# A change to a kernel

A Trainium2 kernel in Tile. Each change is traced through the code before it is run; then its result is given, and at the end why.

## The inputs

From the reference program:

~~~python
D_MODEL = 1024
BATCH = 1
SEQ = 256
DEPTH = 1
MEM_LEN = 256
HEAD_DIM = 64
N_HEADS = D_MODEL // HEAD_DIM
N_KV_GROUPS = 4
HEADS_PER_GROUP = N_HEADS // N_KV_GROUPS
CMP_BLOCK = 32
CMP_STRIDE = 16
SEL_BLOCK = 64
SEL_TOP_N = 16
WINDOW = 512
Q_BLOCK = 128
SEL_Q_CHUNK = 16
CONV_CH = D_MODEL
CONV_WIDTH = 31
X_HEADS = 4
X_HEAD_DIM = D_MODEL // X_HEADS
D_FF = int(math.ceil(8 * D_MODEL / 3 / 256)) * 256
REL_BUCKETS = 32
REL_MAX_DIST = 128
EPS = 1e-6
SPLIT_SIZES = (
    2 * CONV_CH,
    N_HEADS * HEAD_DIM,
    N_KV_GROUPS * HEAD_DIM,
    N_KV_GROUPS * HEAD_DIM,
    N_KV_GROUPS * HEAD_DIM,
    N_KV_GROUPS * HEAD_DIM,
    N_KV_GROUPS * HEAD_DIM,
    N_KV_GROUPS * HEAD_DIM,
    3 * N_HEADS,
    D_MODEL,
    D_MODEL,
)
N_IN = sum(SPLIT_SIZES)
SPLIT_POINTS = tuple(int(v) for v in np.cumsum(SPLIT_SIZES)[:-1])
D_MIX = D_MODEL
D_A = D_MIX // 2
D_B = D_MIX - D_A
A_GROUPS = 8
A_GROUP_DIM = D_A // A_GROUPS
CHUNK = 128
B_HEADS = 8
N_KEYS = 128
def setup_inputs(seed=0):
    out = dict(first_inputs(seed))
    for name, value in second_inputs(seed + 1).items():
        if name != "x":
            out[name + "_2"] = value
    return out
def setup_inputs(seed=0):
    import zlib
    import numpy as np
    out = dict(_drawn_inputs(seed))
    spreads = {}
    factors = {'norm_mix_g': 3.104,
     'conv_ln_g': 2.726,
     'norm_x_g': 6.649,
     'ln_v_g_2': 10.55,
     'ln_v_b_2': 9.861,
     'b_spatial_2': 10.412,
     'out_norm_a_g_2': 10.774,
     'out_norm_b_g_2': 10.305,
     'norm2_g_2': 9.936,
     'final_norm_g_2': 8.178,
     'conv_dw_b': 3.234,
     'conv_ln_b': 4.726,
     'norm_ffn_g': 4.305}
    for name, (base, spread) in spreads.items():
        noise = np.random.default_rng([zlib.crc32(name.encode()), seed]).standard_normal(out[name].shape)
        drawn = base * np.exp(spread * noise) if base else spread * noise
        out[name] = __import__('jax').numpy.asarray(drawn.astype(out[name].dtype))
    for name, factor in factors.items():
        out[name] = (out[name] * factor).astype(out[name].dtype)
    return out
~~~

## The kernel

This version passes the check below. Parts that the changes do not touch are left out, as marked.

~~~python
import math
from collections import deque
from contextlib import ExitStack
import numpy as np
import concourse.bass as bass
import concourse.tile as tile
from concourse import mybir
from concourse._compat import with_exitstack
from concourse.masks import make_identity
F32 = mybir.dt.float32
F32R = mybir.dt.float32r
U32 = mybir.dt.uint32
BF16 = mybir.dt.bfloat16
ACTF = mybir.ActivationFunctionType
# ... lines 15 to 17 left out
P = 128
S = 256
D = 1024
KK = D // P
DFF = 2816
EPS = 1e-6
NEG = -1e30
CW = 31
# ... lines 26 to 28 left out
class Stream:
    def __init__(self, nc, raws, pairs, chunks, plain):
        self.nc, self.free, self.pairs, self.chunks, self.plain = nc, list(raws), pairs, chunks, plain
# ... lines 32 to 38 stand in the diff
            buf = self.free.pop(0)
            n = src.shape[1]
            self.nc.sync.dma_start(out=buf[:, 0:n], in_=src)
            self.raw.append((buf, n))
            self.n_loaded += 1
    def release(self, buf):
        if buf is self.retired:
            self.retired = None
        else:
            self.free.append(buf)
# ... lines 49 to 54 left out
    def split(self, upto):
        while self.n_split < min(upto, len(self.chunks)):
            self.load()
            buf, n = self.raw.popleft()
# ... lines 59 to 65 stand in the diff
                hi, lo = (t[:, 0:n] for t in pair)
                self.nc.scalar.copy(out=hi, in_=raw)
                self.nc.vector.tensor_tensor(out=lo, in0=raw, in1=hi.bitcast(F32), op=ALU.subtract)
                self.parts.append((hi, lo))
                self.release(buf)
# ... lines 71 to 77 stand in the diff
        self.ahead += 1
    def drop_pair(self, pair):
        self.pairs = [p for p in self.pairs if p is not pair]
        self.ahead -= 1
    def flush(self):
        late, self.late = self.late, []
        for f in late:
            f()
    def defer(self, f):
        self.late.append(f)
    def next(self, name, ahead=None):
        assert self.chunks[self.n_used][0] == name, (self.chunks[self.n_used][0], name)
        self.split(self.n_used + 1 + (self.ahead if ahead is None else ahead))
        self.n_used += 1
        self.flush()
        return self.parts.popleft()
def drive(g):
    return next(g, "end") != "end"
@with_exitstack
def tile_model(ctx: ExitStack, tc: tile.TileContext, I: dict, out: bass.AP, dbg=None):
    nc = tc.nc
    V, A, T = nc.vector, nc.scalar, nc.tensor
    ctx.enter_context(tc.manual_schedule())
    bg = deque()
    def run_bg(budget):
        while bg and budget > 0:
            cost, f = bg.popleft()
            f()
            budget -= cost
# ... lines 107 to 112 left out
    const = ctx.enter_context(tc.tile_pool(name="const", bufs=1))
    xnt_p = ctx.enter_context(tc.tile_pool(name="xnt", bufs=1))
# ... lines 115 to 118 left out
    def listed(*names):
        for nm in names:
            if isinstance(nm, tuple):
                nm, at = nm
                chunks.append((nm, I[nm][at]))
            elif len(I[nm].shape) == 2:
# ... lines 125 to 135 stand in the diff
    raws = fixed(const, 3, F32, "raw")
    dense = ctx.enter_context(ExitStack())
    par = dense.enter_context(tc.tile_pool(name="par", bufs=1))
    st = Stream(nc, raws, list(zip(his, los)), chunks, ("mem", "cmp_w1"))
    def mm_tile():
        return ps_mm.tile([P, 512], F32, tag="mm", name="mm")
    def tp_tile():
        return ps_tp.tile([P, 512], F32, tag="tp", name="tp")
    ident = const.tile([P, P], F32, name="ident")
    make_identity(nc, ident)
    expo = const.tile([P, 2], F32, name="expo")
    nc.gpsimd.memset(expo, -0.5)
    x_dram = tc.dram_tile([P, 2, D], F32, name="x_dram")
    def split3(hi, lo, src):
        A.copy(out=hi, in_=src)
        V.tensor_tensor(out=lo, in0=src, in1=hi.bitcast(F32), op=ALU.subtract)
# ... lines 152 to 173 left out
    def cols2(name, ah, al, evac, ahead=None):
        w = st.next(name, ahead)
        ps = mm_tile()
        form2(ps[:, 0:S], w, ah, al, 0)
        yield
        form2(ps[:, S:2 * S], w, ah, al, 1)
        st.defer(lambda: evac(ps))
        yield
    def cols1(name, ah, al, evac):
        pp = [mm_tile(), mm_tile()]
        for c in range(2):
            w = st.next(name)
            for tt in range(2):
                form1(pp[tt], w, ah, al, 4 * c, 4, tt, 0, 512, c == 0, c == 1)
                if c == 1:
                    st.defer(lambda tt=tt: evac(tt, pp[tt]))
                yield
# ... lines 191 to 197 stand in the diff
            for tt in range(2):
                for hf in range(2):
# ... lines 200 to 203 left out
        for tt in range(2):
            for hf in range(2):
# ... lines 206 to 220 stand in the diff
    def rms_scale(pool, dst, src, width, gain):
        junk = pool.tile([P, D], BF16, tag="junk", bufs=1, name="junk")
        ss = pool.tile([P, 1], F32, tag="ss", name="ss")
        A.activation(out=junk[:, 0:width], in_=src, func=ACTF.Square, accum_out=ss)
        rstd_of(ss, ss, 1.0 / width, 1)
        V.scalar_tensor_tensor(out=dst, in0=src, scalar=ss, in1=gain, op0=ALU.mult, op1=ALU.mult)
    def transpose_split(src, hh, hl, tt, by=None):
# ... lines 228 to 240 left out
    res = dense.enter_context(tc.tile_pool(name="res", bufs=1))
    ht_p = dense.enter_context(tc.tile_pool(name="ht", bufs=1))
    wk = dense.enter_context(tc.tile_pool(name="wk", bufs=2))
    def x_tile():
# ... lines 245 to 251 stand in the diff
        return t
    def new_ht():
        hh = ht_p.tile([P, KK, S], F32R, tag="hh", name="hh")
# ... lines 255 to 261 stand in the diff
            c = slice(hf * 512, (hf + 1) * 512)
# ... lines 263 to 283 stand in the diff
    cbias = m1.tile([P, 2, 16, 16], F32, name="cbias")
# ... lines 285 to 301 stand in the diff
    brev = []
    for n, tag in enumerate(("cacc", "qT")):
# ... lines 304 to 309 stand in the diff
    for n, nm in enumerate(("conv_dw_b", "conv_ln_g", "conv_ln_b")):
        nc.gpsimd.dma_start(out=cvec[:, n, :], in_=I[nm])
# ... lines 312 to 317 left out
    cw2 = m1.tile([64, 2, 64], F32, name="cw2")
    nc.gpsimd.dma_start(out=cw2, in_=I["cmp_w2"])
# ... lines 320 to 357 stand in the diff
    def conv_tap(j, w):
        V.scalar_tensor_tensor(out=cacc[:, j, :], in0=vpad[:, j, w:w + S], scalar=dww[:, j, w:w + 1],
# ... lines 360 to 366 stand in the diff
                for w in range(CW):
                    for i in (j - 1, j):
                        bg.append((0.4, (lambda i=i: conv_first(i)) if w == 0 else (lambda i=i, w=w: conv_tap(i, w))))
# ... lines 370 to 375 stand in the diff
    nsa = res.tile([P, 2, D], F32, tag="x", name="nsa")
    nsah = nsa.rearrange("p t (h d) -> p t h d", h=16)
    zkv = m1.tile([P, 2, 4, S], F32, tag="ynew", name="zkv")
# ... lines 379 to 385 stand in the diff
                nc.gpsimd.dma_start(out=zkv[0:64, n, g, :], in_=src)
                nc.gpsimd.dma_start(out=zkv[64:P, n, g, 0:S - 1], in_=src[:, 1:S])
        return evac
    for n in range(2):
        all_of(cols2("w_c", hh, hl, z_evac(n)), 1.2)
    qT = m1.tile([P, 8, S], F32, tag="qT", name="qT")
# ... lines 392 to 397 stand in the diff
    nc.gpsimd.memset(zs, 0.0)
    cw1 = st.next("cmp_w1").rearrange("p (n l e) -> p n l e", n=2, l=16)
    def compress():
# ... lines 401 to 410 left out
        w2d = m2.tile([P, 4, P], F32, tag="pT", name="w2d")[0:64, 0, :].rearrange("p (a d) -> p a d", a=2)
        V.tensor_copy(out=w2d, in_=bc(cw2[:, 0:1, :], [64, 2, 64]))
        ps = tp_tile()
        T.matmul(out=ps[:, 0:64], lhsT=w2d.rearrange("p a d -> p (a d)"),
                 rhs=zs[:, 0, :, :].rearrange("p g n -> p (g n)"), start=True, stop=True)
        V.tensor_copy(out=kcT.rearrange("p g n -> p (g n)"), in_=ps[:, 0:64])
        for hf in range(2):
            zr = m2.tile([P, 4, P], F32, tag="pT", name="zr")[0:64, 0, :].rearrange("p (h n) -> p h n", h=8)
# ... lines 419 to 422 left out
            V.tensor_tensor(out=vbd[:, hf, :, :], in0=bc(ps[:, 0:64].unsqueeze(1), [P, 8, 64]),
                            in1=bc(bd16.unsqueeze(2), [P, 8, 64]), op=ALU.mult)
# ... lines 425 to 438 stand in the diff
                            in1=cbias[:, tt].rearrange("p (g e r) n -> p g e (r n)", g=2, e=2)[:, :, e], op=ALU.add)
        mx = m2.tile([P, 16], F32, tag="cmx", name="cmx")
        V.tensor_reduce(out=mx, in_=sc, axis=AX.X, op=ALU.max)
        V.tensor_tensor(out=sc, in0=sc, in1=bc(mx.unsqueeze(2), [P, 16, 16]), op=ALU.subtract)
        A.activation(out=sc, in_=sc, func=ACTF.Exp)
# ... lines 444 to 447 left out
        V.tensor_reduce(out=sm, in_=sc, axis=AX.X, op=ALU.add)
        V.tensor_scalar(out=sm, in0=sm, scalar1=1e-30, scalar2=None, op0=ALU.max)
        V.reciprocal(out=sm, in_=sm)
# ... lines 451 to 464 stand in the diff
    vsw = m1.tile([P, 2, 2, S], F32, name="vsw")
    cp = compress()
    for _ in cols1("w_v", hh, hl, lambda tt, ps: A.copy(out=vsw[:, tt, :, :].rearrange("p b n -> p (b n)"), in_=ps)):
# ... lines 468 to 471 left out
    for tt in range(2):
        ps = mm_tile()
# ... lines 474 to 479 left out
        A.activation(out=gate[:, tt, :], in_=ps[:, 0:48], func=ACTF.Sigmoid)
# ... lines 481 to 483 left out
    def attention():
        jobs = [(g, tt, r) for g in range(4) for tt in (1, 0) for r in range(4)]
        state = {}
        def scores(job):
# ... lines 488 to 492 left out
                     rhs=ksw[po:po + 64, g // 2, :, 0:n], start=True, stop=True)
            if r == 0:
# ... lines 495 to 501 stand in the diff
                                       op0=ALU.add, op1=ALU.min, accum_out=mx[:, br:br + 1])
                A.activation(out=pr[:, br, 0:n], in_=sn[:, br, 0:n], func=ACTF.Exp, scale=-1.0,
                             bias=mx[:, br:br + 1], accum_out=state["sums"][:, r, br:br + 1])
            return job, pr, state["sums"]
        def transposed(job, pr, sums):
            g, tt, r = job
            nk = tt + 1
            tps = tp_tile()
            for br in range(2):
                for c in range(nk):
                    o = (br * nk + c) * P
                    T.transpose(out=tps[:, o:o + P], in_=pr[:, br, c * P:(c + 1) * P], identity=ident)
            pT = m2.tile([P, 4, P], F32, tag="pT", name="pT").rearrange("p c q -> p (c q)")[:, 0:2 * nk * P]
            A.copy(out=pT, in_=tps[:, 0:2 * nk * P])
            return job, pT.rearrange("p (b c q) -> p b c q", b=2, c=nk), sums
        def values(job, pv, sums):
# ... lines 518 to 526 left out
            if r == 3:
# ... lines 528 to 531 left out
                tmp = m2.tile([P, 4, 2, 64], F32, tag="sn", name="pvs")
                V.tensor_tensor(out=tmp.rearrange("p h b d -> p (h b) d"), in0=acc.rearrange("p h b d -> p (h b) d"),
                                in1=bc(cf.rearrange("p h b -> p (h b)").unsqueeze(2), [P, 8, 64]), op=ALU.mult)
# ... lines 535 to 571 stand in the diff
    gens = [cols1("w_g", hh, hl, gate_evac(n)) for n in range(2)]
    mps = tp_tile()
    mm3(mps[:, 0:S], [(ones_c, cacc[:, j, :]) for j in range(KK)])
    V.tensor_tensor(out=cacc, in0=cacc, in1=bc(mps[:, 0:S].unsqueeze(1), [P, KK, S]), op=ALU.subtract)
    A.activation(out=sq, in_=cacc, func=ACTF.Square)
    all_of(gens[0])
    vps = tp_tile()
    for tt in range(2):
# ... lines 580 to 591 stand in the diff
    ch = m1.tile([P, KK, S], F32R, tag="vpad", name="ch")
    cl = m1.tile([P, KK, S], F32R, tag="qT", name="cl")
# ... lines 594 to 597 left out
    def conv_evac(tt, hf, ps):
        c = slice(hf * 512, (hf + 1) * 512)
# ... lines 600 to 607 stand in the diff
    mix.close()
    ext = dense.enter_context(tc.tile_pool(name="ext", bufs=1))
# ... lines 610 to 612 left out
    xa1 = xat.enter_context(tc.tile_pool(name="xa1", bufs=1))
    xa2 = xat.enter_context(tc.tile_pool(name="xa2", bufs=2))
# ... lines 615 to 621 stand in the diff
    ol_ = xa1.tile([P, KK, S], F32R, name="xol")
    xq = {}
    def x_query(h):
        w = st.next("xq_w")
        ps = tp_tile()
# ... lines 627 to 629 left out
        A.activation(out=t.rearrange("p c t -> p (c t)"), in_=ps, func=ACTF.Copy, scale=1.0 / 16)
# ... lines 631 to 633 left out
        ps = tp_tile()
        sv = ps.rearrange("p (t m) -> p t m", t=2)
        for tt in range(2):
            mm3(sv[:, tt, :], [(q[:, c, tt * P:(tt + 1) * P], xk[:, 2 * h + c, :]) for c in range(2)])
        mx = xa2.tile([P, 2], F32, tag="xmx", name="xmx")
        V.tensor_reduce(out=mx, in_=sv, axis=AX.X, op=ALU.max, negate=True)
        pr = xa2.tile([P, 2, S], F32, tag="xpr", name="xpr")
        sm = xa2.tile([P, 2], F32, tag="xsm", name="xsm")
        for tt in range(2):
            A.activation(out=pr[:, tt, :], in_=sv[:, tt, :], func=ACTF.Exp, bias=mx[:, tt:tt + 1], accum_out=sm[:, tt:tt + 1])
        V.reciprocal(out=sm, in_=sm)
        for tt in range(2):
# ... lines 646 to 648 left out
        tps = tp_tile()
        tv = tps.rearrange("p (c t q) -> p c t q", c=2, t=2)
        for tt in range(2):
            for c in range(2):
                T.transpose(out=tv[:, c, tt, :], in_=pr[:, tt, c * P:(c + 1) * P], identity=ident)
        pT = xa2.tile([P, 2, S], F32, tag="xpT", name="xpT")
        A.copy(out=pT.rearrange("p c q -> p (c q)"), in_=tps)
        return pT
    def x_values(h, pT):
        ops = tp_tile()
# ... lines 659 to 662 left out
    xo = [[mm_tile() for _ in range(2)] for _ in range(2)]
    def x_out(c):
        w = st.next("xo_w")
        for tt in range(2):
# ... lines 667 to 670 left out
    for h in range(4):
        pr = x_scores(h)
# ... lines 673 to 676 left out
        pT = x_transposed(pr)
        x_values(h, pT)
# ... lines 679 to 689 stand in the diff
    f1 = ffn.enter_context(tc.tile_pool(name="f1", bufs=1))
    f2 = ffn.enter_context(tc.tile_pool(name="f2", bufs=2))
    fh = f1.tile([P, DFF // P, S], F32R, name="fh")
    fl_ = f1.tile([P, DFF // P, S], F32R, name="fl")
    def ffn_evac(j):
        def evac(ps):
            hid = f2.tile([P, S], F32, tag="hid", name="hid")
            A.activation(out=hid, in_=ps[:, 0:S], func=ACTF.Silu)
            V.tensor_tensor(out=hid, in0=hid, in1=ps[:, S:2 * S], op=ALU.mult)
            split3(fh[:, j, :], fl_[:, j, :], hid)
# ... lines 700 to 702 left out
    g_f = f1.tile([P, D], F32, name="g_f")
    A.dma_start(out=g_f, in_=I["final_norm_g"].partition_broadcast(P))
# ... lines 705 to 720 stand in the diff
    s1 = b2.enter_context(tc.tile_pool(name="s1", bufs=1))
    s2 = b2.enter_context(tc.tile_pool(name="s2", bufs=2))
    mixo = s1.tile([P, 2, D], F32, name="mixo")
# ... lines 724 to 731 left out
    gv512 = s1.tile([P, 4, 512], F32, name="gv512")
    for n, nm in enumerate(("ln_v_g_2", "ln_v_b_2", "out_norm_a_g_2", "out_norm_b_g_2")):
        nc.gpsimd.dma_start(out=gv512[:, n, :], in_=I[nm].partition_broadcast(P))
    dqT = res.tile([P, 2, 4, S], F32, tag="xk", name="dqT")
# ... lines 736 to 741 stand in the diff
            A.activation(out=src.rearrange("p h a d -> p (h a d)"), in_=ps, func=ACTF.Copy, scale=0.125 if n == 0 else 1.0)
            dst = s2.tile([P, 8, 2, 32], F32, tag="rdst", name="rdst")
# ... lines 744 to 765 left out
        for _ in cols1("w_qkv_2", hh, hl, rope_evac(n)):
# ... lines 767 to 770 left out
    for _ in cols1("w_qkv_2", hh, hl, lambda tt, ps: A.copy(out=dv[:, tt, :], in_=ps)):
# ... lines 772 to 776 left out
    def dilated():
        jobs = [(tt, h) for tt in range(2) for h in range(8)]
# ... lines 779 to 794 left out
        def transposed(job, pr, sums):
            tps = tp_tile()
            for c in range(2):
                T.transpose(out=tps[:, c * P:(c + 1) * P], in_=pr[:, c * P:(c + 1) * P], identity=ident)
            pT = s2.tile([P, 2, P], F32, tag="dpT", name="dpT")
            A.copy(out=pT.rearrange("p c q -> p (c q)"), in_=tps[:, 0:256])
            return job, pT, sums
        def values(job, pT, sums):
            tt, h = job
            if h == 0:
                state["pv"] = ps_pv.tile([P, 8, 64], F32, tag="pv", name="pv")
            mm3(state["pv"][:, h, :], [(pT[:, c, :], dv[:, c, h * 64:(h + 1) * 64]) for c in range(2)])
            if h == 7:
                V.reciprocal(out=sums, in_=sums)
                V.tensor_tensor(out=bout[:, tt, :].rearrange("p (h d) -> p h d", h=8), in0=state["pv"],
                                in1=bc(sums.unsqueeze(2), [P, 8, 64]), op=ALU.mult)
                rms_scale(wk, mixo[:, tt, 512:], bout[:, tt, :], 512, gv512[:, 3, :])
        p1 = p2 = None
        for job in jobs + [None, None]:
            p0 = scores(job) if job else None
            q1 = transposed(*p1) if p1 else None
            if p2:
# ... lines 817 to 838 stand in the diff
            pv = ps.rearrange("p (g n d) -> p g n d", g=4, n=2)
            for g in range(4):
                gg = 4 * c + g
                T.matmul(out=pv[:, g, :, :], lhsT=wsT[:, gg, :], rhs=vn[:, :, gg * 64:(gg + 1) * 64], start=True, stop=True)
            for tt in range(2):
# ... lines 844 to 860 stand in the diff
    for tt in range(2):
        transpose_split(mixo[:, tt, :], yh, yl, tt)
    xnh = xnt_p.tile([P, 2, KK, S], F32R, tag="xnt", name="xnt")
# ... lines 864 to 870 stand in the diff
    dense.close()
    peer = ctx.enter_context(tc.tile_pool(name="peer", bufs=1))
    skT = peer.tile([P, 2, P], F32, name="skT")
    A.dma_start(out=skT, in_=I["sub_keys_2"])
    iota_f = peer.tile([P, P], F32, name="iota_f")
    A.dma_start(out=iota_f, in_=I["c_iota"])
# ... lines 877 to 903 left out
        def evac(ps):
            qts[h] = scr2[:, 6144 + (h % 2) * 512:6144 + (h % 2 + 1) * 512]
            A.copy(out=qts[h], in_=ps)
# ... lines 907 to 910 left out
        for tt in range(2):
# ... lines 912 to 914 left out
        def evac():
            A.copy(out=sco[:, :, h, :, :], in_=sps.rearrange("p (t a k) -> p t a k", t=2, a=2))
            to_dbg(f"s{h}", sco[:, :, h, :, :])
            for tt in range(2):
                for a in range(2):
                    topk(v16[:, tt, h, a, :], i16u[:, tt, h, a, :], sco[:, tt, h, a, :], 0.26)
        st.defer(evac)
    for h in range(8):
        for n, _ in enumerate(cols2("w_query_2", xh, xl, query_evac(h))):
# ... lines 924 to 967 left out
        V.tensor_tensor(out=s_[:, 0], in0=bc(iota_f.unsqueeze(1), [P, 4, P]),
                        in1=bc(idxT[:, 0, t0:t0 + 4].unsqueeze(2), [P, 4, P]), op=ALU.is_equal)
# ... lines 970 to 978 left out
        ps = tp_tile()
# ... lines 980 to 985 left out
        V.tensor_tensor(out=o[:, :, 0:there], in0=o[:, :, 0:there], in1=pv[:, :, 0:there], op=ALU.mult)
# ... lines 987 to 989 left out
        def evac():
            pv = ps.rearrange("p (i t) -> p i t", i=2)
            o = act[:, 2 * c:2 * c + 2, :]
            if n_t == 0:
                A.activation(out=o.rearrange("p i t -> p (i t)"), in_=ps, func=ACTF.Gelu_apprx_tanh)
                return
            if n_t < S:
                A.activation(out=o[:, :, n_t:], in_=pv[:, :, n_t:], func=ACTF.Gelu_apprx_tanh)
            A.activation(out=pv[:, :, 0:n_t], in_=pv[:, :, 0:n_t], func=ACTF.Gelu_apprx_tanh)
            V.tensor_tensor(out=o[:, :, 0:n_t], in0=o[:, :, 0:n_t], in1=pv[:, :, 0:n_t], op=ALU.mult)
# ... lines 1000 to 1007 left out
        for b, ps in [(b, weigh_products(b)) for b in todo]:
            weigh_act(b, ps, 2 * c)
        weighed = made
        ps = mm_tile()
# ... lines 1012 to 1045 left out
    wring = xnt_p.tile([P, 4, 2, 2, S], F32R, tag="xnt", name="wring")
    pp = [[mm_tile() for _ in range(2)] for _ in range(2)]
# ... lines 1048 to 1056 left out
        for tt in range(2):
# ... lines 1058 to 1062 left out
    junk = fin[:, 3072:4096]
    ss = fin[:, 4096:4098]
    nc.gpsimd.dma_start(out=x2, in_=x_dram)
    nc.gpsimd.dma_start(out=gf, in_=I["final_norm_g_2"].partition_broadcast(P))
    for tt in range(2):
        for hf in range(2):
            o = x2[:, tt, hf * 512:(hf + 1) * 512]
            V.tensor_tensor(out=o, in0=o, in1=pp[tt][hf], op=ALU.add)
        A.activation(out=junk, in_=x2[:, tt, :], func=ACTF.Square, accum_out=ss[:, tt:tt + 1])
        rstd_of(ss[:, tt:tt + 1], ss[:, tt:tt + 1], 1.0 / D, 1)
        V.scalar_tensor_tensor(out=x2[:, tt, :], in0=x2[:, tt, :], scalar=ss[:, tt:tt + 1], in1=gf, op0=ALU.mult, op1=ALU.mult)
# ... lines 1074 to 1102 left out
        "c_neg": np.tile(np.where(dist < 0, NEG, 0.0).astype(f), (16, 1)),
# ... lines 1104 to 1114 left out
    u, q, kc, vc, ks, vs, kw, vw, gates, g_conv, g_attn = [w[:, s:e] for s, e in zip(cut[:-1], cut[1:])]
# ... lines 1116 to 1160 left out
    for nm in ("norm_mix_g", "norm_x_g", "norm_ffn_g", "norm1_g_2", "norm2_g_2", "ln_v_g_2", "ln_v_b_2",
               "out_norm_a_g_2", "out_norm_b_g_2"):
# ... lines 1163 to 1178 left out
~~~

## The check

Each version is built for the chip and then run in the instruction-level simulator with its race detector on. The run must end, and the outputs must be finite and agree with the reference within bounds. A version can fail by a data race, a semaphore race, a deadlock, NaN or inf, wrong values, a read of memory that it has not written, or a refusal by the build. The simulator fills memory that was never written with NaN and refuses most reads of bytes that still belong to an earlier tile. Tile gives a tile its slot at its first write; tiles of one tag take their slots in the order in which the code first writes them, while other ready work may be reordered; a deadlock over slots is found when the kernel is built.

## Change 1, to the kernel above

~~~diff
--- before.py
+++ after.py
@@ -32,7 +32,7 @@
         self.n_loaded = self.n_split = self.n_used = 0
         self.raw, self.parts, self.late = deque(), deque(), []
         self.ahead = len(pairs) - 1
-        self.kept = self.retired = None
+        self.kept, self.retired = deque(), None
     def load(self):
         while self.free and self.n_loaded < len(self.chunks):
             src = self.chunks[self.n_loaded][1]
@@ -59,7 +59,7 @@
             raw = buf[:, 0:n]
             if self.chunks[self.n_split][0] in self.plain:
                 self.parts.append(raw)
-                self.kept = buf
+                self.kept.append(buf)
             else:
                 pair = self.pairs.pop(0)
                 self.pairs.append(pair)
@@ -71,7 +71,7 @@
                 self.load()
             self.n_split += 1
     def give_back(self):
-        self.release(self.kept)
+        self.release(self.kept.popleft())
         self.load()
     def add_pair(self, pair):
         self.pairs.insert(0, pair)
@@ -125,11 +125,11 @@
                 chunks.append((nm, I[nm]))
             else:
                 chunks.extend((nm, I[nm][c]) for c in range(I[nm].shape[0]))
-    listed("mem", ("xkv_k", 0), ("xkv_k", 1), "w_u", "w_k", "w_c", "w_q", "cmp_w1", "w_v", "w_gates",
-           "xkv_v", ("w_g", 4), ("w_g", 5), ("w_g", 6), ("w_g", 7),
-           ("w_g", 0), ("w_g", 1), ("w_g", 2), ("w_g", 3), "conv_pw_w", ("xkv_k", 2), "w_out", ("xkv_k", 3),
-           "xq_w", "xo_w",
-           "ffn_in_w", "ffn_out_w", "w_qkv_2", "w_uv_2", "w_out_2", "w_query_2", "expert_u_2", "expert_v_2")
+    listed("w_u", "w_k", "w_c", "w_q", "mem", "cmp_w1", "w_v", "w_gates",
+           ("xkv_k", 0), ("xkv_k", 1), ("xkv_k", 2), "xkv_v", ("w_g", 4), ("w_g", 5), ("w_g", 6), ("w_g", 7),
+           ("w_g", 0), ("w_g", 1), ("w_g", 2), ("w_g", 3), "conv_pw_w", "w_out", ("xkv_k", 3),
+           "xq_w", "xo_w", "ffn_in_w", "ffn_out_w", ("w_uv_2", 0), ("w_uv_2", 1), "w_qkv_2", ("w_uv_2", 2), ("w_uv_2", 3),
+           "w_out_2", "w_query_2", "expert_u_2", "expert_v_2")
     def fixed(pool, n, dt, name):
         return [pool.tile([P, CF], dt, name=f"{name}{k}") for k in range(n)]
     his, los = fixed(const, 2, F32R, "hi"), fixed(const, 2, F32R, "lo")
@@ -191,7 +191,22 @@
     def all_of(g, budget=0.0):
         for _ in g:
             run_bg(budget)
-    def rows_c(name, n_chunks, ah, al, evac, done=None, mid=None):
+    def finish(pp, evac, root=None, turn=None, mid=None):
+        for tt in range(2):
+            for hf in range(2):
+                evac(tt, hf, pp[tt][hf])
+            if root is not None:
+                root(tt)
+            if tt == 0 and st.ahead < 2:
+                st.split(st.n_used + 1)
+        if mid is not None:
+            mid()
+        if turn is not None:
+            turn(0)
+            turn(1)
+        st.split(st.n_used + st.ahead)
+        st.flush()
+    def rows_c(name, n_chunks, ah, al, **ends):
         pp = [[mm_tile() for _ in range(2)] for _ in range(2)]
         for c in range(n_chunks - 2):
             w = st.next(name)
@@ -206,15 +221,7 @@
                 form1(pp[tt][hf], w0, ah, al, 2 * c, 2, tt, hf * 512, 512, c == 0, False)
             for hf in range(2):
                 form1(pp[tt][hf], w1, ah, al, 2 * c + 2, 2, tt, hf * 512, 512, False, True)
-        for tt in range(2):
-            for hf in range(2):
-                evac(tt, hf, pp[tt][hf])
-            if done is not None:
-                done(tt)
-            if mid is not None and tt == 0:
-                mid()
-        st.split(st.n_used + 1)
-        st.flush()
+        finish(pp, **ends)
     def rstd_of(dst, ss, scale, n):
         V.tensor_scalar(out=dst, in0=ss, scalar1=scale, scalar2=EPS, op0=ALU.mult, op1=ALU.add)
         nc.gpsimd.tensor_tensor(out=dst, in0=dst, in1=bc(expo[:, 0:1], [P, n]), op=ALU.pow)
@@ -245,7 +252,8 @@
         return res.tile([P, 2, D], F32, tag="x", name="x")
     x = x_tile()
     for tt in range(2):
-        A.dma_start(out=x[:, tt, :], in_=I["x"][tt * P:(tt + 1) * P, :])
+        nc.sync.dma_start(out=x[:, tt, :], in_=I["x"][tt * P:(tt + 1) * P, :])
+    st.load()
     def gain_tile(name):
         t = par.tile([P, D], F32, tag="gain", bufs=1, name="gain")
         A.dma_start(out=t, in_=I[name].partition_broadcast(P))
@@ -255,7 +263,7 @@
         hl = ht_p.tile([P, KK, S], F32R, tag="hl", name="hl")
         return hh, hl
     def norm_steps(src, gain, hh, hl, xg):
-        ss = {}
+        ss, dg = {}, {}
         def half(tt, hf):
             if hf == 0:
                 ss[tt] = wk.tile([P, 2], F32, tag="ss2", name="ss2")
@@ -263,21 +271,22 @@
             junk = wk.tile([P, 512], BF16, tag="junk2", name="junk2")
             A.activation(out=junk, in_=src[:, tt, c], func=ACTF.Square, accum_out=ss[tt][:, hf:hf + 1])
             V.tensor_tensor(out=xg[:, tt, c], in0=src[:, tt, c], in1=gain[:, c], op=ALU.mult)
-        def done(tt):
+        def root(tt):
             r = wk.tile([P, 1], F32, tag="rs1", name="rs1")
             V.tensor_scalar(out=r, in0=ss[tt][:, 0:1], scalar1=ss[tt][:, 1:2], scalar2=D * EPS, op0=ALU.add, op1=ALU.add)
             nc.gpsimd.tensor_tensor(out=r, in0=r, in1=expo[:, 0:1], op=ALU.pow)
-            dg = wk.tile([P, P], F32, tag="diag", name="diag")
-            V.tensor_scalar(out=dg, in0=ident, scalar1=r, scalar2=32.0, op0=ALU.mult, op1=ALU.mult)
-            transpose_split(xg[:, tt, :], hh, hl, tt, by=dg)
-        return half, done
+            dg[tt] = wk.tile([P, P], F32, tag="diag", name="diag")
+            V.tensor_scalar(out=dg[tt], in0=ident, scalar1=r, scalar2=32.0, op0=ALU.mult, op1=ALU.mult)
+        def turn(tt):
+            transpose_split(xg[:, tt, :], hh, hl, tt, by=dg[tt])
+        return half, root, turn
     def residual_norm(x, gain, hh, hl, xg):
-        half, done = norm_steps(x, gain, hh, hl, xg)
+        half, root, turn = norm_steps(x, gain, hh, hl, xg)
         def evac(tt, hf, ps):
             o = x[:, tt, hf * 512:(hf + 1) * 512]
             V.tensor_tensor(out=o, in0=o, in1=ps, op=ALU.add)
             half(tt, hf)
-        return evac, done
+        return dict(evac=evac, root=root, turn=turn)
     mix = dense.enter_context(ExitStack())
     m1 = mix.enter_context(tc.tile_pool(name="m1", bufs=1))
     bias = m1.tile([P, 16, S], F32, tag="bias", name="bias")
@@ -285,17 +294,25 @@
     early = ExitStack()
     e1 = early.enter_context(tc.tile_pool(name="e1", bufs=1))
     rb = e1.tile([32, 16], F32, name="rb")
-    nc.gpsimd.dma_start(out=rb, in_=I["rel_bias"])
     oneh = e1.tile([32, 512], F32, name="oneh")
-    nc.gpsimd.dma_start(out=oneh, in_=I["c_bucket"])
     brow = e1.tile([16, 512], F32, name="brow")
-    nc.gpsimd.dma_start(out=brow, in_=I["c_neg"])
     flip = e1.tile([P, P], F32, name="flip")
-    nc.gpsimd.dma_start(out=flip, in_=I["c_flip"])
-    st.split(1)
+    gain = gain_tile("norm_mix_g")
+    for t, nm in ((rb, "rel_bias"), (oneh, "c_bucket"), (brow, "c_neg"), (flip, "c_flip")):
+        A.dma_start(out=t, in_=I[nm])
+    hh, hl = new_ht()
+    xg = m1.tile([P, 2, D], F32, tag="ynew", name="xg")
+    half, root, turn = norm_steps(x, gain, hh, hl, xg)
+    for tt in range(2):
+        half(tt, 0)
+        half(tt, 1)
+        root(tt)
     b_ps = tp_tile()
     T.matmul(out=b_ps[0:16, :], lhsT=rb, rhs=oneh, start=True, stop=True)
     V.tensor_tensor(out=brow, in0=b_ps[0:16, :], in1=brow, op=ALU.add)
+    turn(0)
+    turn(1)
+    st.split(1)
     b_dram = tc.dram_tile([16, 512], F32, name="b_dram")
     nc.gpsimd.dma_start(out=b_dram, in_=brow)
     b_ap = b_dram[:, :]
@@ -304,6 +321,8 @@
         t = m1.tile([P, 8, S], F32, tag=tag, name="brev")
         nc.gpsimd.dma_start(out=t, in_=bass.AP(tensor=b_ap.tensor, offset=b_ap.offset + n * 8 * 512, ap=[[1, P], [512, 8], [1, S]]))
         brev.append(t)
+    vpad = m1.tile([P, KK, CW - 1 + S], F32, tag="vpad", name="vpad")
+    nc.gpsimd.memset(vpad[:, :, 0:CW - 1], 0.0)
     dww = m1.tile([P, KK, CW], F32, name="dww")
     nc.gpsimd.dma_start(out=dww, in_=I["conv_dw_w"])
     cvec = m1.tile([P, 3, KK], F32, name="cvec")
@@ -320,38 +339,12 @@
     ones_c = m1.tile([P, P], F32, name="ones_c")
     nc.gpsimd.memset(ones_c, 1.0 / D)
     nc.gpsimd.memset(cbias, NEG)
-    hh, hl = new_ht()
-    xg = m1.tile([P, 2, D], F32, tag="ynew", name="xg")
-    half, done = norm_steps(x, gain_tile("norm_mix_g"), hh, hl, xg)
-    for tt in range(2):
-        half(tt, 0)
-        half(tt, 1)
-        done(tt)
-    memhl = xnt_p.tile([P, 2, KK, S], F32R, tag="xnt", name="memhl")
-    memh, meml = memhl[:, 0], memhl[:, 1]
-    xk = res.tile([P, 8, S], F32, tag="xk", name="xk")
-    xv = res.tile([P, 2, D], F32, tag="xv", name="xv")
-    split3(memh, meml, st.next("mem", 0).rearrange("p (k t) -> p k t", k=KK))
-    st.give_back()
-    def mem_keys(c, ahead=None):
-        return cols2("xkv_k", memh, meml,
-                     lambda ps: A.copy(out=xk[:, 2 * c:2 * c + 2, :].rearrange("p c t -> p (c t)"), in_=ps), ahead)
-    def mem_values_evac(n):
-        return lambda tt, ps: A.copy(out=xv[:, tt, n * 512:(n + 1) * 512], in_=ps)
-    all_of(mem_keys(0))
-    for n in range(2):
+    def bias_flip(n):
         for c in range(4):
             ps = tp_tile()
             T.matmul(out=ps, lhsT=flip, rhs=brev[n][:, 2 * c:2 * c + 2, :].rearrange("p h k -> p (h k)"), start=True, stop=True)
             A.copy(out=bias[:, 8 * n + 2 * c:8 * n + 2 * c + 2, :].rearrange("p h k -> p (h k)"), in_=ps)
-    nc.gpsimd.tensor_copy(out=cbias[:, 0, :, 0:7], in_=bias[:, :, 159::16])
-    nc.gpsimd.tensor_copy(out=cbias[:, 1, :, 0:15], in_=bias[:, :, 31::16])
-    early.close()
-    m2 = mix.enter_context(tc.tile_pool(name="m2", bufs=2))
-    all_of(mem_keys(1))
-    vpad = m1.tile([P, KK, CW - 1 + S], F32, tag="vpad", name="vpad")
-    nc.gpsimd.memset(vpad[:, :, 0:CW - 1], 0.0)
-    cacc = m1.tile([P, KK, S], F32, tag="cacc", name="cacc")
+    cacc = None
     def conv_first(j):
         V.tensor_scalar(out=cacc[:, j, :], in0=vpad[:, j, 0:S], scalar1=dww[:, j, 0:1],
                         scalar2=cvec[:, 0, j:j + 1], op0=ALU.mult, op1=ALU.add)
@@ -360,7 +353,7 @@
                                in1=cacc[:, j, :], op0=ALU.mult, op1=ALU.add)
     def glu_evac(j):
         def evac(ps):
-            sg = m2.tile([P, 2 * S], F32, tag="sn", name="sg")[:, 0:S]
+            sg = wk.tile([P, S], F32, tag="sg", name="sg")
             A.activation(out=sg, in_=ps[:, S:2 * S], func=ACTF.Sigmoid)
             V.tensor_tensor(out=vpad[:, j, CW - 1:], in0=ps[:, 0:S], in1=sg, op=ALU.mult)
             if j % 2:
@@ -370,6 +363,14 @@
         return evac
     for j in range(KK):
         all_of(cols2("w_u", hh, hl, glu_evac(j)), 1.2)
+        if j == 1:
+            bias_flip(0)
+            bias_flip(1)
+            nc.gpsimd.tensor_copy(out=cbias[:, 0, :, 0:7], in_=bias[:, :, 159::16])
+            nc.gpsimd.tensor_copy(out=cbias[:, 1, :, 0:15], in_=bias[:, :, 31::16])
+            early.close()
+            m2 = mix.enter_context(tc.tile_pool(name="m2", bufs=2))
+            cacc = m1.tile([P, KK, S], F32, tag="cacc", name="cacc")
     ksw = m1.tile([P, 2, 2, S], F32, name="ksw")
     for br in range(2):
         all_of(cols2("w_k", hh, hl, lambda ps, br=br: A.copy(out=ksw[:, :, br, :], in_=ps.rearrange("p (g t) -> p g t", g=2))), 1.2)
@@ -379,7 +380,7 @@
     nc.gpsimd.memset(zkv[64:P, :, :, S - 1:S], 0.0)
     def z_evac(n):
         def evac(ps):
-            kc = m2.tile([P, 2, S], F32, tag="pr", name="kc")
+            kc = m2.tile([P, 2, S], F32, tag="pr", bufs=3, name="kc")
             A.copy(out=kc.rearrange("p g t -> p (g t)"), in_=ps)
             for g in range(4):
                 src = kc[(g % 2) * 64:(g % 2) * 64 + 64, g // 2, :]
@@ -392,6 +393,17 @@
     for c in range(4):
         all_of(cols2("w_q", hh, hl, lambda ps, c=c: A.activation(
             out=qT[:, 2 * c:2 * c + 2, :].rearrange("p c t -> p (c t)"), in_=ps, func=ACTF.Copy, scale=0.125)), 1.2)
+    memhl = xnt_p.tile([P, 2, KK, S], F32R, tag="xnt", name="memhl")
+    memh, meml = memhl[:, 0], memhl[:, 1]
+    xk = res.tile([P, 8, S], F32, tag="xk", name="xk")
+    xv = res.tile([P, 2, D], F32, tag="xv", name="xv")
+    split3(memh, meml, st.next("mem").rearrange("p (k t) -> p k t", k=KK))
+    st.give_back()
+    def mem_keys(c, ahead=None):
+        return cols2("xkv_k", memh, meml,
+                     lambda ps: A.copy(out=xk[:, 2 * c:2 * c + 2, :].rearrange("p c t -> p (c t)"), in_=ps), ahead)
+    def mem_values_evac(n):
+        return lambda tt, ps: A.copy(out=xv[:, tt, n * 512:(n + 1) * 512], in_=ps)
     kcT = m1.tile([P, 4, 16], F32, name="kcT")
     vbd = m1.tile([P, 2, 8, 64], F32, name="vbd")
     zs = m1.tile([64, 2, 4, 16], F32, name="zs")
@@ -425,14 +437,14 @@
         yield
     gate = m1.tile([P, 2, 48], F32, name="gate")
     def cmp_attention(tt):
-        pss = [tp_tile(), tp_tile()]
+        pss = [mm_tile(), mm_tile()]
         for h in range(16):
             g, r = h // 4, h % 4
             po = (g % 2) * 64
             o = ((g // 2) * 4 + r) * 16
             T.matmul(out=pss[g % 2][:, o:o + 16], lhsT=qT[po:po + 64, (g // 2) * 4 + r, tt * P:(tt + 1) * P],
                      rhs=kcT[po:po + 64, g, :], start=True, stop=True)
-        sc = m2.tile([P, 512], F32, tag="sn", name="csc")[:, 0:256].rearrange("p (h n) -> p h n", h=16)
+        sc = m2.tile([P, 16, 16], F32, tag="csc", name="csc")
         for e in range(2):
             V.tensor_tensor(out=sc.rearrange("p (g e r) n -> p g e (r n)", g=2, e=2)[:, :, e],
                             in0=pss[e][:, 0:128].rearrange("p (g m) -> p g m", g=2),
@@ -451,14 +463,14 @@
         V.tensor_tensor(out=sm, in0=sm, in1=gate[:, tt, 0:16], op=ALU.mult)
         V.tensor_tensor(out=sc, in0=sc, in1=bc(sm.unsqueeze(2), [P, 16, 16]), op=ALU.mult)
         yield
-        tps = tp_tile()
+        tps = mm_tile()
         for hf in range(2):
             T.transpose(out=tps[:, hf * P:(hf + 1) * P], in_=sc[:, 8 * hf:8 * hf + 8, :].rearrange("p h n -> p (h n)"), identity=ident)
-        pT = m2.tile([P, 4, P], F32, tag="pT", name="cpT")[:, 0:2, :]
+        pT = m2.tile([P, 2, P], F32, tag="cpT", bufs=1, name="cpT")
         A.copy(out=pT.rearrange("p a q -> p (a q)"), in_=tps[:, 0:256])
         yield
         for hf in range(2):
-            ops = tp_tile()
+            ops = mm_tile()
             T.matmul(out=ops, lhsT=pT[:, hf, :], rhs=vbd[:, hf, :, :].rearrange("p h d -> p (h d)"), start=True, stop=True)
             A.copy(out=nsa[:, tt, 512 * hf:512 * (hf + 1)], in_=ops)
         yield
@@ -495,7 +507,7 @@
                 state["sums"] = m2.tile([P, 4, 2], F32, tag="sums", bufs=3, name="sums")
             sn = m2.tile([P, 2, S], F32, tag="sn", name="sn")
             mx = m2.tile([P, 2], F32, tag="mx", name="mx")
-            pr = m2.tile([P, 2, S], F32, tag="pr", name="pr")
+            pr = m2.tile([P, 2, S], F32, tag="pr", bufs=3, name="pr")
             b = bias[:, 4 * g + r, (1 - tt) * P:S]
             for br in range(2):
                 V.tensor_tensor_reduce(out=sn[:, br, 0:n], in0=sv[:, br, :], in1=b, scale=-1.0, scalar=3e38,
@@ -535,37 +547,40 @@
                 o = nsah[:, tt, 4 * g:4 * g + 4, :]
                 for br in range(2):
                     V.tensor_tensor(out=o, in0=o, in1=tmp[:, :, br, :], op=ALU.add)
-        p1 = p2 = None
-        for job in jobs + [None, None]:
-            p0 = scores(job) if job else None
-            q1 = transposed(*p1) if p1 else None
-            if p2:
-                values(*p2)
-            p1, p2 = p0, q1
+        scored, turned = deque(), deque()
+        for n in range(len(jobs) + 3):
+            if n >= 2 and scored:
+                turned.append(transposed(*scored.popleft()))
+            if n >= 3 and len(turned) > (n < len(jobs) + 2):
+                values(*turned.popleft())
+            if n < len(jobs):
+                scored.append(scores(jobs[n]))
             yield
     ysq = m1.tile([P, 2048], F32, tag="ynew", name="y")
     y = ysq.rearrange("p (t d) -> p t d", t=2)
     def gate_evac(n):
         return lambda tt, ps: A.activation(out=y[:, tt, n * 512:(n + 1) * 512], in_=ps, func=ACTF.Sigmoid)
     def fillers():
+        for c in range(3):
+            yield from mem_keys(c)
         for n in range(2):
             yield from cols1("xkv_v", memh, meml, mem_values_evac(n))
         for n in range(2):
-            yield from cols1("w_g", hh, hl, gate_evac(n))
+            yield from cols1("w_g", hh, hl, lambda tt, ps, n=n: A.copy(out=y[:, tt, n * 512:(n + 1) * 512], in_=ps))
     fl = fillers()
-    for tt in range(2):
-        for _ in cmp_attention(tt):
-            drive(fl)
-            run_bg(1.2)
+    cms = [cmp_attention(1), cmp_attention(0)]
     n = 0
     for _ in attention():
-        if n % 2 == 1:
+        if n % 3 != 2:
             drive(fl)
-        run_bg(1.2)
+        if n < 8:
+            drive(cms[n // 4])
+        run_bg(1.3)
         n += 1
     while drive(fl):
-        run_bg(1.2)
+        run_bg(1.3)
     st.flush()
+    A.activation(out=y, in_=y, func=ACTF.Sigmoid)
     V.tensor_tensor(out=nsa, in0=nsa, in1=y, op=ALU.mult)
     run_bg(1e9)
     sq = m1.tile([P, 4096], F32, tag="bias", name="sq")[:, 0:2048].rearrange("p (j t) -> p j t", j=KK)
@@ -580,12 +595,12 @@
         mm3(vps[:, tt:tt + 1], [(sq[:, j, tt * P:(tt + 1) * P], ones_c[:, 0:1]) for j in range(KK)])
     crs = m1.tile([P, 2], F32, name="crs")
     rstd_of(crs, vps[:, 0:2], 1.0, 2)
-    dg = m1.tile([P, 2, P], F32, name="cdiag")
+    dg = m2.tile([P, 2, S], F32, tag="sn", name="cdiag")[:, :, 0:P]
     for tt in range(2):
         V.tensor_scalar(out=dg[:, tt, :], in0=ident, scalar1=crs[:, tt:tt + 1], scalar2=float(D), op0=ALU.mult, op1=ALU.mult)
     drive(gens[1])
     rps = tp_tile()
-    T.matmul(out=rps[:, 0:S], lhsT=ones_c, rhs=dg.rearrange("p t q -> p (t q)"), start=True, stop=True)
+    T.matmul(out=rps[:, 0:S], lhsT=ones_c, rhs=dg, start=True, stop=True)
     V.tensor_tensor(out=cacc, in0=cacc, in1=bc(rps[:, 0:S].unsqueeze(1), [P, KK, S]), op=ALU.mult)
     for j in range(KK):
         A.activation(out=cacc[:, j, :], in_=cacc[:, j, :], func=ACTF.Silu, scale=cvec[:, 1, j:j + 1], bias=cvec[:, 2, j:j + 1])
@@ -600,8 +615,7 @@
         V.tensor_tensor(out=y[:, tt, c], in0=y[:, tt, c], in1=ps, op=ALU.mult)
         V.tensor_tensor(out=y[:, tt, c], in0=y[:, tt, c], in1=nsa[:, tt, c], op=ALU.add)
     yh, yl = new_ht()
-    rows_c("conv_pw_w", 4, ch, cl, conv_evac, done=lambda tt: transpose_split(y[:, tt, :], yh, yl, tt),
-           mid=lambda: all_of(mem_keys(2, 0)))
+    rows_c("conv_pw_w", 4, ch, cl, evac=conv_evac, turn=lambda tt: transpose_split(y[:, tt, :], yh, yl, tt))
     to_dbg("y", y)
     x = x_tile()
     nc.gpsimd.dma_start(out=x, in_=I["x"].rearrange("(t p) d -> p t d", p=P))
@@ -615,7 +629,7 @@
     xg = xa1.tile([P, 2, D], F32, name="xg")
     nh = xa1.tile([P, KK, S], F32R, name="xnh")
     nl = xa1.tile([P, KK, S], F32R, name="xnl")
-    rows_c("w_out", 4, yh, yl, *residual_norm(x, gain_tile("norm_x_g"), nh, nl, xg), mid=lambda: all_of(mem_keys(3, 0)))
+    rows_c("w_out", 4, yh, yl, **residual_norm(x, gain_tile("norm_x_g"), nh, nl, xg), mid=lambda: all_of(mem_keys(3, 0)))
     hh, hl = nh, nl
     to_dbg("x1", x)
     oh_ = xa1.tile([P, KK, S], F32R, name="xoh")
@@ -679,11 +693,7 @@
     x_out(3)
     gain = gain_tile("norm_ffn_g")
     hh, hl = new_ht()
-    evac, done = residual_norm(x, gain, hh, hl, xg)
-    for tt in range(2):
-        for hf in range(2):
-            evac(tt, hf, xo[tt][hf])
-        done(tt)
+    finish(xo, **residual_norm(x, gain, hh, hl, xg))
     to_dbg("x2", x)
     xat.close()
     ffn = dense.enter_context(ExitStack())
@@ -705,16 +715,36 @@
     g_1 = gain_tile("norm1_g_2")
     xg = f1.tile([P, 2, D], F32, name="xg")
     hh, hl = new_ht()
-    half, done = norm_steps(x, g_1, hh, hl, xg)
-    def add_evac(tt, hf, ps):
-        o = x[:, tt, hf * 512:(hf + 1) * 512]
-        V.tensor_tensor(out=o, in0=o, in1=ps, op=ALU.add)
-    def two_norms(tt):
-        rms_scale(wk, x[:, tt, :], x[:, tt, :], D, g_f)
-        for hf in range(2):
-            half(tt, hf)
-        done(tt)
-    rows_c("ffn_out_w", DFF // 256, fh, fl_, add_evac, done=two_norms)
+    xg1 = f1.tile([P, 2, D], F32, name="xg1")
+    ssq, dgs, r1s = {}, {}, {}
+    def evac4(tt, hf, ps):
+        c = slice(hf * 512, (hf + 1) * 512)
+        V.tensor_tensor(out=x[:, tt, c], in0=x[:, tt, c], in1=ps, op=ALU.add)
+        if hf == 0:
+            ssq[tt] = wk.tile([P, 2, 2], F32, tag="ssq", name="ssq")
+        V.tensor_tensor(out=xg1[:, tt, c], in0=x[:, tt, c], in1=g_f[:, c], op=ALU.mult)
+        for k, src in enumerate((x, xg1)):
+            junk = wk.tile([P, 512], BF16, tag="junk2", name="junk2")
+            A.activation(out=junk, in_=src[:, tt, c], func=ACTF.Square, accum_out=ssq[tt][:, k, hf:hf + 1])
+        V.tensor_tensor(out=xg[:, tt, c], in0=xg1[:, tt, c], in1=g_1[:, c], op=ALU.mult)
+    def root4(tt):
+        sq_ = ssq[tt]
+        r1 = wk.tile([P, 1], F32, tag="rs1", name="rs1")
+        r2 = wk.tile([P, 1], F32, tag="rs2", name="rs2")
+        V.tensor_scalar(out=r1, in0=sq_[:, 0, 0:1], scalar1=sq_[:, 0, 1:2], scalar2=1.0 / D, op0=ALU.add, op1=ALU.mult)
+        V.tensor_scalar(out=r1, in0=r1, scalar1=EPS, scalar2=None, op0=ALU.add)
+        nc.gpsimd.tensor_tensor(out=r1, in0=r1, in1=expo[:, 0:1], op=ALU.pow)
+        V.tensor_scalar(out=r2, in0=sq_[:, 1, 0:1], scalar1=sq_[:, 1, 1:2], scalar2=r1, op0=ALU.add, op1=ALU.mult)
+        V.tensor_scalar(out=r2, in0=r2, scalar1=r1, scalar2=1.0 / D, op0=ALU.mult, op1=ALU.mult)
+        V.tensor_scalar(out=r2, in0=r2, scalar1=EPS, scalar2=None, op0=ALU.add)
+        nc.gpsimd.tensor_tensor(out=r2, in0=r2, in1=expo[:, 0:1], op=ALU.pow)
+        dgs[tt] = wk.tile([P, P], F32, tag="diag", name="diag")
+        V.tensor_scalar(out=dgs[tt], in0=ident, scalar1=r1, scalar2=r2, op0=ALU.mult, op1=ALU.mult)
+        r1s[tt] = r1
+    def turn4(tt):
+        transpose_split(xg[:, tt, :], hh, hl, tt, by=dgs[tt])
+        V.tensor_scalar(out=x[:, tt, :], in0=xg1[:, tt, :], scalar1=r1s[tt], scalar2=None, op0=ALU.mult)
+    rows_c("ffn_out_w", DFF // 256, fh, fl_, evac=evac4, root=root4, turn=turn4)
     to_dbg("x4", x)
     ffn.close()
     b2 = dense.enter_context(ExitStack())
@@ -736,6 +766,20 @@
     dv = s1.tile([P, 2, 512], F32, name="dv")
     aout = s1.tile([P, 2, 512], F32, name="aout")
     bout = s1.tile([P, 2, 512], F32, name="bout")
+    ug = s1.tile([P, 2, 512], F32, name="ug")
+    vn = s1.tile([P, 2, 512], F32, name="vn")
+    def v_evac(tt, ps):
+        A.activation(out=vn[:, tt, :], in_=ps, func=ACTF.Gelu_apprx_tanh)
+        stt = s2.tile([P, 6], F32, tag="bst", name="bst")
+        V.bn_stats(out=stt, in_=vn[:, tt, :])
+        mv = s2.tile([P, 2], F32, tag="bmv", name="bmv")
+        V.bn_aggr(out=mv, in_=stt)
+        rs = s2.tile([P, 1], F32, tag="brs", name="brs")
+        rstd_of(rs, mv[:, 1:2], 1.0, 1)
+        V.tensor_scalar(out=vn[:, tt, :], in0=vn[:, tt, :], scalar1=mv[:, 0:1], scalar2=rs, op0=ALU.subtract, op1=ALU.mult)
+        V.tensor_tensor(out=vn[:, tt, :], in0=vn[:, tt, :], in1=gv512[:, 0, :], op=ALU.mult)
+        V.tensor_tensor(out=vn[:, tt, :], in0=vn[:, tt, :], in1=gv512[:, 1, :], op=ALU.add)
+    all_of(cols1("w_uv_2", hh, hl, v_evac))
     def rope_evac(n):
         def evac(tt, ps):
             src = s2.tile([P, 8, 2, 32], F32, tag="rsrc", name="rsrc")
@@ -817,22 +861,8 @@
                 values(*p2)
             p1, p2 = p0, q1
             yield
-    ug = s1.tile([P, 2, 512], F32, name="ug")
-    vn = s1.tile([P, 2, 512], F32, name="vn")
-    def v_evac(tt, ps):
-        A.activation(out=vn[:, tt, :], in_=ps, func=ACTF.Gelu_apprx_tanh)
-        stt = s2.tile([P, 6], F32, tag="bst", name="bst")
-        V.bn_stats(out=stt, in_=vn[:, tt, :])
-        mv = s2.tile([P, 2], F32, tag="bmv", name="bmv")
-        V.bn_aggr(out=mv, in_=stt)
-        rs = s2.tile([P, 1], F32, tag="brs", name="brs")
-        rstd_of(rs, mv[:, 1:2], 1.0, 1)
-        V.tensor_scalar(out=vn[:, tt, :], in0=vn[:, tt, :], scalar1=mv[:, 0:1], scalar2=rs, op0=ALU.subtract, op1=ALU.mult)
-        V.tensor_tensor(out=vn[:, tt, :], in0=vn[:, tt, :], in1=gv512[:, 0, :], op=ALU.mult)
-        V.tensor_tensor(out=vn[:, tt, :], in0=vn[:, tt, :], in1=gv512[:, 1, :], op=ALU.add)
     def gating():
-        yield from cols1("w_uv_2", hh, hl, v_evac)
-        yield from cols1("w_uv_2", hh, hl, lambda tt, ps: A.activation(out=ug[:, tt, :], in_=ps, func=ACTF.Gelu_apprx_tanh))
+        yield from cols1("w_uv_2", hh, hl, lambda tt, ps: A.copy(out=ug[:, tt, :], in_=ps))
         st.flush()
         for c in range(2):
             ps = mm_tile()
@@ -844,17 +874,18 @@
                 o = aout[:, tt, c * 256:(c + 1) * 256].rearrange("p (g d) -> p g d", g=4)
                 V.tensor_tensor(out=o, in0=pv[:, :, tt, :], in1=bc(bsT[:, 4 * c:4 * c + 4].unsqueeze(2), [P, 4, 64]), op=ALU.add)
             yield
-        for tt in range(2):
-            V.tensor_tensor(out=aout[:, tt, :], in0=aout[:, tt, :], in1=ug[:, tt, :], op=ALU.mult)
-            rms_scale(wk, mixo[:, tt, 0:512], aout[:, tt, :], 512, gv512[:, 2, :])
     gt = gating()
     n = 0
     for _ in dilated():
         n += 1
-        if n % 3 != 0 or n < 6:
+        if n % 3 == 2:
             drive(gt)
     while drive(gt):
         pass
+    for tt in range(2):
+        A.activation(out=ug[:, tt, :], in_=ug[:, tt, :], func=ACTF.Gelu_apprx_tanh)
+        V.tensor_tensor(out=aout[:, tt, :], in0=aout[:, tt, :], in1=ug[:, tt, :], op=ALU.mult)
+        rms_scale(wk, mixo[:, tt, 0:512], aout[:, tt, :], 512, gv512[:, 2, :])
     to_dbg("a_out", aout)
     to_dbg("b_out", bout)
     yh, yl = new_ht()
@@ -864,7 +895,7 @@
     xh, xl = xnh[:, 0], xnh[:, 1]
     xg = res.tile([P, 2, D], F32, tag="xv", name="xg")
     st.drop_pair(pair_x)
-    rows_c("w_out_2", 4, yh, yl, *residual_norm(x, gain_tile("norm2_g_2"), xh, xl, xg))
+    rows_c("w_out_2", 4, yh, yl, **residual_norm(x, gain_tile("norm2_g_2"), xh, xl, xg))
     to_dbg("x5", x)
     A.dma_start(out=x_dram, in_=x)
     b2.close()
~~~

### Trace

1. Hunks in order.
   - `kept` becomes a deque; `give_back` pops left.
   - The chunk list is reordered: `mem` after `w_q`, `xkv_k` 0 to 2 before `xkv_v`, `w_uv_2` split around `w_qkv_2`.
   - `finish` replaces the tail of `rows_c`: all evacuations, then `mid`, `turn`, `split`, `flush`.
   - The `x` load moves to the sync queue. `norm_steps` splits into `root` and `turn` (tag `diag`).
   - The first norm moves ahead of the bias work. `vpad` is made earlier; `m2` and `cacc` are made inside the `w_u` loop.
   - `sg` moves to `wk`, `pr` gets 3 buffers, and tags `csc` and `cpT` are new. `cmp_attention` uses `mm` banks.
   - `attention` gains one step of lag; `fillers` and its drivers change; the sigmoid on `y` is done once.
   - `cdiag` becomes a slice of an `sn` tile.
   - `evac4`, `root4` and `turn4` merge two norms, with a new `xg1`.
   - `v_evac` runs before rope; the Gelu on `ug` runs last.

2. Does the list match consumption? The consumers take 8 `w_u`, 2 `w_k`, 2 `w_c`, 4 `w_q`, `mem`, `cmp_w1`, 2 `w_v`, `w_gates`, `mem_keys(0..2)`, 4 `xkv_v`, `w_g` 4 to 7 from `fillers`, `w_g` 0 to 3 from `gens`, `conv_pw_w`, `w_out`, and `xkv_k` 3 from `mid`. Later, uv 0 and 1 feed `v_evac`, six qkv chunks feed three `cols1`, and uv 2 and 3 feed `gating`. This is the listed order, so the name assertion in `next` holds.

3. Can two plain buffers starve the three raws? The last `w_q` call has `ahead` 1 and splits `mem`: `kept=[mem]`. `next("mem")` splits `cmp_w1`: `kept=[mem,cmp]`. The third raw holds `w_v` chunk 0. `give_back` then pops the `mem` buffer, which `split3` has already been written to read, and `load` refills it. `popleft` returns the right buffer; the old scalar would have held `cmp`. Closed.

4. Can `finish` overwrite a live pair? `split(n_used + ahead)` leaves at most `ahead` unread chunks over `ahead + 1` pairs, and all matmuls on used chunks precede it in the code. Around `drop_pair` the last `next` is still the last `w_uv_2` chunk, so as many chunks are outstanding as before. The chunk that leaves the conv tail already split is `w_out` 0 in both versions, so a third pair added after that tail would keep its rotation. Where the pair is added is not printed.

5. Closures over names set late: `conv_first` reads `cacc`, which starts as `None`. `glu_evac(1)`, the first to fill `bg`, is deferred to the `st.next` of j = 2. The block under `if j == 1:` runs before that. `m2` is first used by `z_evac`, later still. `cacc` and `qT` reuse the `brev` tags, and their first writes follow `bias_flip(0)` and `bias_flip(1)`. `vpad` is zeroed in its first 30 columns before any tap.

6. Early norm: `gain` is loaded on the scalar queue before the halves, and `hh`, `hl`, `xg` are made before use. Two `diag` tiles live together fit two buffers in `wk`. `ynew` passes from `xg` to `zkv` to `y`, each written after the readers of the one before. `cbias` is set to `NEG` before the gpsimd copies into it.

7. Attention lag, 32 jobs and n = 0..34. n = 0 and 1 only score. n = 2 transposes job 0. n = 3 transposes job 1 and takes values of job 0. A middle step n = 10 takes values of job 7. n = 33 transposes job 31 and takes values of job 30. n = 34 has one entry in `turned`, and `1 > False` takes job 31. No job is lost. `pT` holds two at most; `pr` has at most two or three live; `sums` of a group is read by 4k+6, with two groups live of three.

8. Is `nsa` written before it is added to? Values of job 3 (tt = 1, r = 3) come at n = 6, and of job 7 (tt = 0) at n = 10. `cms[0]` is driven at n = 0..3 and `cms[1]` at n = 4..7. The printed yields put the `A.copy` into `nsa` in the third segment; lines 444 to 447 are left out and could hold one more, making it the fourth. Either way tt = 1 is written by n = 3 and tt = 0 by n = 7. Both precede the additions.

9. PSUM slots: `xo` holds four `mm` tiles, so the pool has at least four. At n = 0..7 the six filler drives are exactly the three `mem_keys`. Each leaves one tile waiting for its deferred copy, and `next` flushes it before the next tile's first matmul. `cmp_attention` has at most two live, evacuated inside their own segment. Three of four free-pool slots suffice. In `w_out` the four accumulators are evacuated before `mid` takes another.

10. `cdiag`: `rhs=dg` is now [128, 2, 128] with a row step of 256, and the output is `rps[:, 0:S]`, 256 flat. Element counts and order agree: output column t·128+q receives `dg[:, t, q]`. A moving operand with two free dimensions occurs already in `rhs=ksw[po:po + 64, g // 2, :, 0:n]`, though its output shape is in a left-out line. Whether the builder insists on equal ranks is not shown; this stays a small risk.

11. Merged norm: with r1 = (Σx²/D + EPS)^-½, `xg1` = x·g_f, so the true x is `xg1`·r1. r2 uses Σxg1²·r1·r1/D + EPS, which is the mean square of that x. `dgs` is ident·r1·r2, applied to `xg` = xg1·g_1. `turn4` then writes x = xg1·r1. The algebra is exact. `rs1` keeps two tiles for tt = 0 and 1 in two buffers. Scalar pointers are fp32, as the Trainium skill on the Vector engine's scalar operands requires them to share a dtype.

12. SBUF in the mix phase, with CF = 2048 inferred from `w_u`:
   - const 57864, xnt 16384, par 4096, res 24576, ht 16384 give 119304.
   - `wk`: `junk` 2048, `junk2` 2048, `diag` 1024, `sg` 2048 give 126472.
   - `m1` printed tiles come to about 67752, giving 194224.
   - `m2`: 4096 + 6144 + 4096 + 2048 + 1024 = 17408, giving 211632, plus roughly 400 to 800 for small tiles.

   The Trainium skill's SBUF page gives about 208 KiB usable, 212992. It fits by under 1.4 KiB, with left-out tiles unknown. The FFN phase with a 16 KiB extra pair comes to about 210600 plus small tiles. Both are under the limit on the printed lines, not comfortably.

13. Second half: `gv512` is loaded before `v_evac`; `vn` is complete when `w_qkv_2` flushes; `ug` is flushed by `st.flush()` in `gating`. The final Gelu, product and `rms_scale` follow `while drive(gt)`. Sigmoid on the copied `y` follows `st.flush()`, before `nsa` is multiplied. Values are unchanged.

14. No certain fault appears. The remaining risks are the space margin of step 12 and the operand rank of step 10, both build refusals; a slot deadlock is less likely. The riskiest new access is the addition into `nsa` against the interleaved `cmp_attention`, closed by `drive(cms[n // 4])` for n < 8, ahead of n = 6 and n = 10. The forecast is a pass.

Verdict before the run: it passes the check (chance of passing: 77 in 100).

### Result

The version passed the check.

## Why change 1 passed

A near version deadlocked:

~~~text
DeadlockException: Deadlock detected!
Tile sn_1579 (needed by I-1582, InstCustomDveAnt from kernel.py::513) is waiting for a slot of tag 'sn' (without tag= or offset=, a tile's tag is its name) of pool 'm2' (bufs=2); all of that tag's slots are held by csc_1497, csc_1559.
If the tiles on a line above must be live at the same time, raise bufs= for their tag or give some of them another tag.
  line 1206, in kernel: with tile.TileContext(nc) as tc:
~~~

From that version to this one (the hunks that bear on the fault; 4 others are left out):

~~~diff
--- before.py
+++ after.py
@@ -445,5 +445,5 @@
             T.matmul(out=pss[g % 2][:, o:o + 16], lhsT=qT[po:po + 64, (g // 2) * 4 + r, tt * P:(tt + 1) * P],
                      rhs=kcT[po:po + 64, g, :], start=True, stop=True)
-        sc = m2.tile([P, 512], F32, tag="sn", name="csc")[:, 0:256].rearrange("p (h n) -> p h n", h=16)
+        sc = m2.tile([P, 16, 16], F32, tag="csc", name="csc")
         for e in range(2):
             V.tensor_tensor(out=sc.rearrange("p (g e r) n -> p g e (r n)", g=2, e=2)[:, :, e],
@@ -467,5 +467,5 @@
         for hf in range(2):
             T.transpose(out=tps[:, hf * P:(hf + 1) * P], in_=sc[:, 8 * hf:8 * hf + 8, :].rearrange("p h n -> p (h n)"), identity=ident)
-        pT = m2.tile([P, 4, P], F32, tag="pT", name="cpT")[:, 0:2, :]
+        pT = m2.tile([P, 2, P], F32, tag="cpT", bufs=1, name="cpT")
         A.copy(out=pT.rearrange("p a q -> p (a q)"), in_=tps[:, 0:256])
         yield
@@ -569,5 +569,5 @@
             yield from cols1("w_g", hh, hl, lambda tt, ps, n=n: A.copy(out=y[:, tt, n * 512:(n + 1) * 512], in_=ps))
     fl = fillers()
-    cms = [cmp_attention(0), cmp_attention(1)]
+    cms = [cmp_attention(1), cmp_attention(0)]
     n = 0
     for _ in attention():
@@ -575,11 +575,11 @@
             drive(fl)
         if n < 8:
-            drive(cms[n % 2])
+            drive(cms[n // 4])
         run_bg(1.3)
         n += 1
     while drive(fl):
         run_bg(1.3)
+    st.flush()
     A.activation(out=y, in_=y, func=ACTF.Sigmoid)
-    st.flush()
     V.tensor_tensor(out=nsa, in0=nsa, in1=y, op=ALU.mult)
     run_bg(1e9)
~~~

The easiest place to break is the interleaving of `cmp_attention` with `attention`. A compressed-score tile is written in the generator's first segment and last read by `T.transpose` after a `yield`, while `scores` keeps asking for `sn`.

In the near version `csc` had `tag="sn"`, a tag with two buffers, and `drive(cms[n % 2])` opened one `csc` at n = 0 and the other at n = 1. `scores` of job 2 runs at n = 2, before `cms[0]` is driven again. Both slots are then held by tiles whose last readers come later in the code. The message says exactly this: `sn_1579`, needed by I-1582, waits while `csc_1497` and `csc_1559` hold every slot. That I-1582 is job 2's `V.tensor_tensor_reduce` is likely.

The deciding rule, from the message, is that a slot must come free before the tag's next first write. `tag="csc"` ends this cycle, and `drive(cms[n // 4])` also keeps the two generators from overlapping. `tag="cpT"` removes the like claim on `pT`, which the message does not name.

In the kernel before the change `csc` also used `sn`, but each `cmp_attention` ran out before `attention` began. No program was built for the near version, so nothing reached a chip.

The trace in hindsight. Steps 7 to 9 carried the forecast: job counts, `nsa` written before it is added to, and `mm` slots. Recounted, values of jobs 3 and 7 do fall at n = 6 and n = 10, and the six filler drives are three `mem_keys`.



The gap is the `sn` tag: step 7 counts `pT`, `pr` and `sums`, and step 12 only adds `csc` to a byte total, so the slot hazard that `tag="csc"` removes was never tested. Step 13 rightly placed the sigmoid after `st.flush()`.

The pass settles step 10's operand rank and step 12's space. Step 12 rested on unprinted tiles, an inferred CF and a guessed extra pair; step 4 on an unprinted `add_pair` place.

To carry over. When a generator that holds a tile across a `yield` is interleaved with another generator, count, for each tag they share, the tiles whose last reader comes after the other's next first write, and compare that with `bufs`.
